# A change to a kernel

A Trainium2 kernel in Tile. Each change is traced through the code before it is run; then its result is given, and at the end why.

## The inputs

From the reference program:

~~~python
D_MODEL = 2048
BATCH = 1
SEQ = 512
DEPTH = 1
GRID_W = 64
CTX_LEN = 256
D_MIX = D_MODEL
D_S5 = D_MIX // 2
D_CONV = D_MIX - D_S5
S5_GROUP = 16
S5_GROUPS = D_S5 // S5_GROUP
S5_STATE = 64
N_DIR = 2
CONV_WIDTH = 3
D_IN = 2 * D_S5 + 4 * D_CONV
DEEPNORM_ALPHA = (2.0 * DEPTH) ** 0.25
DEEPNORM_BETA = (8.0 * DEPTH) ** -0.25
LN_EPS = 1e-6
DT_MIN = 1e-3
DT_MAX = 1e-1
kernel_name = 'hybrid_s5_shortconv_deepnorm_dit'
_drawn_inputs = setup_inputs
def setup_inputs(seed: int = 0) -> dict:
    key = jax.random.key(seed)
    ks = jax.random.split(key, 24)
    f32 = jnp.float32
    def nrm(k, shape, s):
        return s * jax.random.normal(k, shape, f32)
    s5_a = (DEPTH, N_DIR, S5_GROUPS, S5_STATE)
    s5_b = (DEPTH, N_DIR, S5_GROUPS, S5_STATE, S5_GROUP)
    s5_c = (DEPTH, N_DIR, S5_GROUPS, S5_GROUP, S5_STATE)
    n_idx = jnp.arange(S5_STATE, dtype=f32)
    return {
        'x': nrm(ks[0], (BATCH, SEQ, D_MODEL), 1.0),
        'c': nrm(ks[1], (BATCH, D_MODEL), 1.0),
        'ctx': nrm(ks[2], (BATCH, CTX_LEN, D_MODEL), 1.0),
        'c_ctx': nrm(ks[3], (D_MODEL,), 1.0),
        'w_ada': nrm(ks[4], (DEPTH, D_MODEL, 3 * D_MODEL), 0.5 * D_MODEL ** -0.5),
        'b_ada': nrm(ks[5], (DEPTH, 3 * D_MODEL), 0.02),
        'w_in': nrm(ks[6], (DEPTH, D_MODEL, D_IN), D_MODEL ** -0.5),
        's5_a_re': -0.5 + nrm(ks[7], s5_a, 0.01),
        's5_a_im': math.pi * n_idx + nrm(ks[8], s5_a, 0.01),
        's5_log_dt': jax.random.uniform(ks[9], (DEPTH, N_DIR, S5_GROUPS), f32,
                                        math.log(DT_MIN), math.log(DT_MAX)),
        's5_b_re': nrm(ks[10], s5_b, (2 * S5_GROUP) ** -0.5),
        's5_b_im': nrm(ks[11], s5_b, (2 * S5_GROUP) ** -0.5),
        's5_c_re': nrm(ks[12], s5_c, S5_STATE ** -0.5),
        's5_c_im': nrm(ks[13], s5_c, S5_STATE ** -0.5),
        's5_d': nrm(ks[14], (DEPTH, D_S5), 1.0),
        'w_glu': nrm(ks[15], (DEPTH, D_S5, D_S5), D_S5 ** -0.5),
        'b_glu': nrm(ks[16], (DEPTH, D_S5), 0.02),
        'conv_w': nrm(ks[17], (DEPTH, CONV_WIDTH, D_CONV), CONV_WIDTH ** -0.5),
        'conv_b': nrm(ks[18], (DEPTH, D_CONV), 0.02),
        'w_out': nrm(ks[19], (DEPTH, D_MIX, D_MODEL), DEEPNORM_BETA * D_MIX ** -0.5),
        'ln_g': 1.0 + nrm(ks[20], (DEPTH, D_MODEL), 0.02),
        'ln_b': nrm(ks[21], (DEPTH, D_MODEL), 0.02),
    }
def setup_inputs(seed=0):
    import zlib
    import numpy as np
    out = dict(_drawn_inputs(seed))
    spreads = {}
    factors = {'ctx': 64.0,
     'c_ctx': 64.0,
     'b_ada': 6.986,
     's5_a_re': 64.0,
     's5_a_im': 64.0,
     's5_log_dt': 64.0,
     's5_b_re': 64.0,
     's5_b_im': 64.0,
     's5_c_re': 64.0,
     's5_c_im': 64.0,
     'w_glu': 6.407,
     'b_glu': 64.0,
     'conv_b': 32.255,
     'ln_g': 8.265,
     'ln_b': 7.949}
    for name, (base, spread) in spreads.items():
        noise = np.random.default_rng([zlib.crc32(name.encode()), seed]).standard_normal(out[name].shape)
        drawn = base * np.exp(spread * noise) if base else spread * noise
        out[name] = __import__('jax').numpy.asarray(drawn.astype(out[name].dtype))
    for name, factor in factors.items():
        out[name] = (out[name] * factor).astype(out[name].dtype)
    return out
~~~

## The kernel

This version passes the check below. Parts that the changes do not touch are left out, as marked.

~~~python
import math
from contextlib import ExitStack
import concourse.bass as bass
import concourse.tile as tile
from concourse import mybir
from concourse._compat import with_exitstack
F32 = mybir.dt.float32
F32R = mybir.dt.float32r
I32 = mybir.dt.int32
AF = mybir.ActivationFunctionType
OP = mybir.AluOpType
P = 128
D = 2048
KT = 16
SEQ = 512
CTX = 256
L = 8
NCH = 64
NCX = 32
NU = NCH + NCX
NG = 64
H = 16
ALPHA = 2.0 ** 0.25
EPS = 1e-6
MAGIC = 12582912.0
class _Clock:
    def __init__(self):
        self.t = {"pe": 0.0, "dve": 0.0, "act": 0.0, "pool": 0.0, "sp": 0.0}
        self.hw = self.floor = self.bw = 0.0
        self.last = None
        self.wr, self.rd, self.who = {}, {}, {}
    @staticmethod
    def key(x):
        return getattr(x, "tensor", x).name
    def ready(self, *xs):
        return max(self.wr.get(self.key(x), 0.0) for x in xs)
    def free(self, x):
        k = self.key(x)
        return max(self.wr.get(k, 0.0), self.rd.get(k, 0.0))
class _Pool:
    def __init__(self, cm, clock):
        self._cm, self._c, self._rings, self._all = cm, clock, {}, []
    def __enter__(self):
        self._p = self._cm.__enter__()
        self._floor = self._c.floor
        return self
    def __exit__(self, *a):
        if a[0] is None:
            self._c.floor = max([self._c.floor] + [self._c.free(t) for t in self._all])
        return self._cm.__exit__(*a)
    def tile(self, shape, dt, name, tag=None, bufs=1):
        t = self._p.tile(shape, dt, name=name, tag=tag or name, bufs=bufs)
        ring = self._rings.setdefault(tag or name, [])
        ring.append(t)
        self._all.append(t)
        self._c.rd[self._c.key(t)] = self._c.free(ring.pop(0)) if len(ring) > bufs else self._floor
        return t
class _Timed:
    def __init__(self, engine, name, clock):
        self._e, self._n, self._c = engine, name, clock
# ... lines 61 to 77 left out
    def __getattr__(self, what):
        f = getattr(self._e, what)
        def call(*a, **k):
# ... lines 81 to 97 left out
            else:
                if e == "dve" and any(c.key(x) == c.last for x in ins):
                    start += 0.12
                end = start + self.cost(what, a)
# ... lines 102 to 119 left out
):
# ... lines 121 to 123 left out
    ve, ac = _Timed(nc.vector, "dve", clk), _Timed(nc.scalar, "act", clk)
    pe, gp, sp = _Timed(nc.tensor, "pe", clk), _Timed(nc.gpsimd, "pool", clk), _Timed(nc.sync, "sp", clk)
    def pool(**k):
        return _Pool(tc.tile_pool(**k), clk)
    base = ctx.enter_context(pool(name="base", bufs=1))
    dram = ctx.enter_context(tc.tile_pool(name="dram", bufs=1, space=bass.MemoryType.DRAM))
# ... lines 130 to 132 left out
    def spill(nm, shape):
        return [dram.tile(shape, F32, name=f"{nm}{i}") for i in range(8)]
# ... lines 135 to 139 left out
    def slot(name, dt=F32):
        return base.tile([P, SEQ], dt, name=name, tag="hk", bufs=32)
    def cslot(name, dt=F32):
        return hcp.tile([P, CTX], dt, name=name, tag="hc", bufs=32)
    ident = base.tile([P, P], F32, name="ident")
    ones = base.tile([P, P], F32, name="ones")
    cs = base.tile([P, KT, 32], F32, name="cs")
    ss = base.tile([P, KT, 2, 2], F32, name="ss")
    bss = base.tile([P, KT, 2], F32, name="bss")
    cvw = base.tile([P, 8, 3], F32, name="cvw")
    cvb = base.tile([P, 8], F32, name="cvb")
    bgl = base.tile([P, 8], F32, name="bgl")
    def tt(out, a, b, op, e=None):
        (e or ve).tensor_tensor(out, a, b, op=op)
    LA, SA = 7, 2
    raws, his = {}, {}
    items = []
    def pair():
        return [base.tile([P, 512], F32R, name=nm, tag=nm, bufs=3) for nm in ("whi", "wlo")]
    def add(src, consume, alloc=pair):
        items.append((src, consume, alloc))
    st = {"load": 0, "split": 0, "pos": 0}
    def load():
        j = st["load"]
        r = base.tile([P, 512], F32, name="raw", tag="raw", bufs=5)
        sp.dma_start(r, items[j][0])
        raws[j] = r
        st["load"] += 1
    def ahead(i):
        while st["load"] < min(i + LA + 1, len(items)) or st["split"] < min(i + SA + 1, len(items)):
            if st["split"] < min(i + SA + 1, st["load"]):
                j = st["split"]
                hi, lo = items[j][2]()
                r = raws.pop(j)
                ac.activation(hi, r, AF.Copy)
                tt(lo, r, hi.bitcast(F32), OP.subtract)
                his[j] = (hi, lo)
                st["split"] += 1
            else:
                load()
    gens, pend = [], []
    def later(t, fn):
        pend.append((t + 0.5, fn))
    def bg(slack=2.0):
        while True:
# ... lines 185 to 190 left out
            for g in list(gens):
                if ck["dve"] >= ck["pe"] + slack:
                    return
                try:
                    if next(g) != "stall":
                        moved = True
                        break
# ... lines 198 to 203 left out
    def until(cond):
        while not cond():
            yield "stall"
    def drain():
        while gens or pend:
            ck["pe"] += 0.5
            bg()
    def need(cond):
        while not cond():
            ck["pe"] += 0.5
            bg()
    def run_items(upto, idle=False):
        while st["pos"] < upto and (gens or pend or not idle):
            i = st["pos"]
            ahead(i)
            items[i][1](*his.pop(i))
            st["pos"] += 1
            bg()
    PW = prm.tile([P, 2, L, NG], F32, name="PW")
    MW = prm.tile([P, 2, 2, NG], F32, name="MW")
    MC = prm.tile([P, 2, 2, NG], F32, name="MC")
    MT = [prm.tile([P, 2, 2, NG], F32, name=f"MT{i}") for i in range(5)]
    dsk = prm.tile([P, 8, 2], F32, name="dsk")
    lam = prm.tile([P, 3, NG], F32, name="lam")
    eye16 = prm.tile([P, H], F32, name="eye16")
    def make_m(m, z):
        ve.tensor_copy(m[:, 0, 0], z[:, 0])
        ve.tensor_copy(m[:, 0, 1], z[:, 0])
        ve.tensor_copy(m[:, 1, 0], z[:, 1])
        ve.tensor_scalar(m[:, 1, 1], z[:, 1], -1.0, None, op0=OP.mult)
    def bc(ap, n):
        return ap.unsqueeze(1).to_broadcast([ap.shape[0], n] + list(ap.shape[1:]))
    def cmul(o, m, z, tmp):
        tt(tmp, m, bc(z, 2), OP.mult)
        tt(o, tmp[:, 0], tmp[:, 1, ::-1], OP.add)
    def s5_params(hp):
        ve.tensor_copy(eye16, ident[:, 0:H])
        for j in range(1, 4):
            tt(eye16, eye16, ident[:, 32 * j:32 * j + H], OP.add)
        are, aim, ldt = lam[:, 0], lam[:, 1], lam[:, 2]
        n = 0
        def tmp():
            nonlocal n
            n += 1
            return hp.tile([P, NG], F32, name=f"pt{n}", tag="pt", bufs=22)
        def ts(o, a, s1, s2, o1, o2=None):
            if o2 is None:
                ve.tensor_scalar(o, a, s1, None, op0=o1)
            else:
                ve.tensor_scalar(o, a, s1, s2, op0=o1, op1=o2)
        def stt(o, a, s, b, o1, o2):
            ve.scalar_tensor_tensor(o, a, s, b, op0=o1, op1=o2)
        def rnd(o, a, mul, off):
            ts(o, a, mul, off, OP.mult, OP.add)
            ts(o, o, MAGIC, None, OP.add)
            ts(o, o, MAGIC, None, OP.subtract)
        def exp(o, v):
            xc, k, r, y, m = tmp(), tmp(), tmp(), tmp(), tmp()
            ki = hp.tile([P, NG], I32, name=f"ki{n}", tag="ki", bufs=2)
            ts(xc, v, -87.0, 88.0, OP.max, OP.min)
            rnd(k, xc, 1.44269504088896341, 0.0)
            yield 0
            stt(r, k, -0.693359375, xc, OP.mult, OP.add)
            stt(r, k, 2.12194440e-4, r, OP.mult, OP.add)
            ts(y, r, 1.9875691500e-4, None, OP.mult)
            for cf in (1.3981999507e-3, 8.3334519073e-3, 4.1665795894e-2, 1.6666665459e-1, 0.5, 1.0):
                stt(y, y, cf, r, OP.add, OP.mult)
                yield 0
            ts(y, y, 1.0, None, OP.add)
            ts(k, k, 127.0, 8388608.0, OP.add, OP.mult)
            ve.tensor_copy(ki, k)
            tt(y, y, ki.bitcast(F32), OP.mult)
            ts(m, v, -87.0, None, OP.is_ge)
            tt(o, y, m, OP.mult)
        yield from until(lambda: st["pos"] > 18)
        dt, e, th = tmp(), tmp(), tmp()
        yield from exp(dt, ldt)
        yield 0
        tt(th, are, dt, OP.mult)
        yield from exp(e, th)
        yield 0
        tt(th, aim, dt, OP.mult)
        k, r, z, s, c = tmp(), tmp(), tmp(), tmp(), tmp()
        rnd(k, th, 0.636619772367581343, 0.0)
        stt(r, k, -1.5703125, th, OP.mult, OP.add)
        stt(r, k, -4.837512969970703125e-4, r, OP.mult, OP.add)
        stt(r, k, -7.54978995489188e-8, r, OP.mult, OP.add)
        tt(z, r, r, OP.mult)
        ts(s, z, -1.9515295891e-4, 8.3321608736e-3, OP.mult, OP.add)
        tt(s, s, z, OP.mult)
        stt(s, s, -1.6666654611e-1, z, OP.add, OP.mult)
        tt(s, s, r, OP.mult)
        tt(s, s, r, OP.add)
        ts(c, z, 2.443315711809948e-5, -1.388731625493765e-3, OP.mult, OP.add)
        tt(c, c, z, OP.mult)
        stt(c, c, 4.166664568298827e-2, z, OP.add, OP.mult)
        stt(c, c, -0.5, z, OP.add, OP.mult)
        ts(c, c, 1.0, None, OP.add)
        yield 0
        k2, k4, m1, m2, m3, sn, cn = (tmp() for _ in range(7))
        rnd(k2, k, 0.5, -0.25)
        stt(m1, k2, -2.0, k, OP.mult, OP.add)
        rnd(k4, k2, 0.5, -0.25)
        stt(m2, k4, -2.0, k2, OP.mult, OP.add)
        tt(m3, m1, m2, OP.mult)
        stt(m3, m3, -2.0, m1, OP.mult, OP.add)
        tt(m3, m3, m2, OP.add)
        ts(m2, m2, -2.0, 1.0, OP.mult, OP.add)
        ts(m3, m3, -2.0, 1.0, OP.mult, OP.add)
        ts(k2, m1, -1.0, 1.0, OP.mult, OP.add)
        tt(sn, s, k2, OP.mult)
        tt(k4, c, m1, OP.mult)
        tt(sn, sn, k4, OP.add)
        tt(cn, c, k2, OP.mult)
        tt(k4, s, m1, OP.mult)
        tt(cn, cn, k4, OP.add)
        tt(sn, sn, m2, OP.mult)
        tt(cn, cn, m3, OP.mult)
        yield 0
        pw = [hp.tile([P, 2, NG], F32, name=f"pw{i}", tag="pw", bufs=3) for i in range(3)]
        t4 = hp.tile([P, 2, 2, NG], F32, name="pt4")
        a1 = hp.tile([P, 2, NG], F32, name="a1")
        cf = hp.tile([P, 2, NG], F32, name="cf")
        tt(a1[:, 0], e, cn, OP.mult)
        tt(a1[:, 1], e, sn, OP.mult)
        M1 = hp.tile([P, 2, 2, NG], F32, name="M1")
        make_m(M1, a1)
        nr, dn, u1, u2 = tmp(), tmp(), tmp(), tmp()
        ts(nr, a1[:, 0], -1.0, None, OP.add)
        tt(dn, are, are, OP.mult)
        tt(u1, aim, aim, OP.mult)
        tt(dn, dn, u1, OP.add)
        ve.reciprocal(dn, dn)
        tt(u1, nr, are, OP.mult)
        tt(u2, a1[:, 1], aim, OP.mult)
        tt(u1, u1, u2, OP.add)
        tt(cf[:, 0], u1, dn, OP.mult)
        tt(u1, a1[:, 1], are, OP.mult)
        tt(u2, nr, aim, OP.mult)
        tt(u1, u1, u2, OP.subtract)
        tt(cf[:, 1], u1, dn, OP.mult)
        make_m(MC, cf)
        yield 0
        cmul(pw[2], M1, cf, t4)
        make_m(MW, pw[2])
        yield 0
        cur = pw[0]
        ve.memset(cur[:, 0], 1.0)
        ve.memset(cur[:, 1], 0.0)
        for i in range(8):
            gp.tensor_copy(PW[0:64, :, 7 - i, :], cur[0:64])
            gp.tensor_copy(PW[64:128, :, i, :], cur[64:128])
            if i == 0:
                cur = a1
            else:
                nx = pw[1 + i % 2]
                cmul(nx, M1, cur, t4)
                cur = nx
            yield 0
        for i in range(5):
            make_m(MT[i], cur)
            if i < 4:
                nx = pw[1 + i % 2]
                cmul(nx, MT[i], cur, t4)
                cur = nx
            yield 0
    def head():
        with pool(name="head", bufs=1) as hp, \
                pool(name="hps", bufs=1, space=bass.MemoryType.PSUM) as ps:
            c2 = hp.tile([P, KT, 2], F32, name="c2")
            sp.dma_start(c2, c2_in)
            jp = hp.tile([P, P], I32, name="jp")
            gp.iota(jp, pattern=[[1, P]], base=0, channel_multiplier=-1)
            ve.tensor_scalar(ident, jp, 0.0, None, op0=OP.is_equal)
            gp.memset(ones, 1.0)
            gp.memset(cs, 0.0)
            ac.activation(cs[:, :, 0:2], c2, AF.Silu)
            xt = {}
            def load_x(q):
                t = hp.tile([P, D], F32, name="xt", tag="wa", bufs=7)
                if q == 0:
                    for f in range(4):
                        sp.dma_start(t[:, f * 512:(f + 1) * 512], x_in[0:P, f * 512:(f + 1) * 512])
                    xt[q] = t
                    return
                sp.dma_start(t, x_in[q * P:(q + 1) * P] if q < 4 else ctx_in[(q - 4) * P:(q - 3) * P])
                xt[q] = t
            def load_ada(k, hf):
                t = hp.tile([P, D], F32, name="wa", tag="wa", bufs=7)
                (ac if k + hf == 0 else gp).dma_start(t, wada_ss[k, hf])
                return t.rearrange("p (k c) -> p k c", k=8)
            epst = hp.tile([P, 1], F32, name="epst")
            ve.memset(epst, EPS)
            ev = 0
            order = [(k, hf) for k in range(KT) for hf in range(2)]
            wa = {}
            nload = 0
            def ada_ahead(n):
                nonlocal nload
                while nload < min(n, len(order)):
                    wa[order[nload]] = load_ada(*order[nload])
                    nload += 1
            for q in range(6):
                load_x(q)
            acc = [ps.tile([P, 512], F32, name=f"acc{i}") for i in range(6)]
            aps = ps.tile([P, 512], F32, name="aps")
            cps = ps.tile([P, 512], F32, name="cps")
            for k in range(KT):
                if k < 14:
                    xl[k], xc[k] = slot("xl"), cslot("xc")
                else:
                    xl[k] = hp.tile([P, SEQ], F32, name=f"xl{k}")
                    xc[k] = hp.tile([P, CTX], F32, name=f"xc{k}")
            sts, rss = {}, {}
            def stats(q):
                stt = hp.tile([P, 4, 6], F32, name="bst", tag="bst", bufs=2)
                mv = hp.tile([P, 2], F32, name="mv", tag="mv", bufs=3)
                for f in range(4):
                    ve.bn_stats(stt[:, f], xt[q][:, f * 512:(f + 1) * 512])
                    yield
                ve.bn_aggr(mv, stt)
                sts[q] = mv
                rss[q] = rstd_a(hp, mv[:, 1:2], epst)
                yield
            def norm(q):
                t = xt[q]
                yield from rstd_b(rss[q], sts[q][:, 1:2])
                ve.tensor_scalar(t, t, sts[q][:, 0:1], rss[q][:, 3:4], op0=OP.subtract, op1=OP.mult)
            def turn(q):
                t = xt[q]
                for k4 in range(4):
                    b = acc[(4 * q + k4) % 6]
                    for k in range(4):
                        kk = k4 * 4 + k
                        pe.transpose(b[:, k * P:(k + 1) * P], t[:, kk * P:(kk + 1) * P], ident)
                    for k in range(4):
                        kk = k4 * 4 + k
                        dst = xl[kk][:, q * P:(q + 1) * P] if q < 4 else xc[kk][:, (q - 4) * P:(q - 3) * P]
                        ac.activation(dst, b[:, k * P:(k + 1) * P], AF.Copy)
            def ada(k, hf):
                w = wa.pop((k, hf))
                for j in range(8):
                    pe.matmul(aps[32 * (j % 4):32 * (j % 4) + 32, 0:256], cs[:, hf * 8 + j], w[:, j],
                              start=hf == 0 and j < 4, stop=hf == 1 and j > 3)
                ada_ahead(2 * k + hf + 8)
            def do_k(k, whi, wlo, ms):
                lh, ll, ch, cl = hhi[k], hlo[k], chi[k], clo[k]
                for m in ms:
                    wh, wl = whi[:, m * P:(m + 1) * P], wlo[:, m * P:(m + 1) * P]
                    la = acc[m]
                    ca = acc[4 + m // 2][:, (m % 2) * 256:(m % 2) * 256 + 256]
                    for n_, (w, a, b) in enumerate(((wh, lh, ch), (wh, ll, cl), (wl, lh, ch))):
                        first, last = k == 0 and n_ == 0, k == KT - 1 and n_ == 2
                        pe.matmul(la, w, a, start=first, stop=last)
                        pe.matmul(ca, w, b, start=first and m % 2 == 0, stop=last and m % 2 == 1,
                                  skip_group_check=True)
            hbox["do_k"] = do_k
            def combine(k):
                part = hp.tile([P, 256], F32, name="part", tag="part", bufs=2)
                ac.activation(part, aps[:, 0:256], AF.Copy)
                yield
                for f in range(2):
                    pe.transpose(cps[:, f * P:(f + 1) * P], part[:, f * P:(f + 1) * P], ident)
                s = ss[:, k]
                p4 = cps[:, 0:256].rearrange("p (f j m) -> p f m j", f=2, j=4)[:, :, 0:2]
                ve.tensor_reduce(s, p4, op=OP.add, axis=mybir.AxisListType.X)
                tt(s, s, bss[:, k].unsqueeze(2).to_broadcast([P, 2, 2]), OP.add)
                ve.tensor_scalar(s[:, 1], s[:, 1], 1.0, None, op0=OP.add)
                yield
            def modulate(k):
                hhi[k], hlo[k] = slot("hhi", F32R), slot("hlo", F32R)
                chi[k], clo[k] = cslot("chi", F32R), cslot("clo", F32R)
                for m, x, hi, lo in ((0, xl, hhi, hlo), (1, xc, chi, clo)):
                    sh, sc = ss[:, k, 0, m:m + 1], ss[:, k, 1, m:m + 1]
                    ac.activation(hi[k], x[k], AF.Identity, scale=sc, bias=sh)
                    ve.tensor_scalar(x[k], x[k], sc, sh, op0=OP.mult, op1=OP.add)
                    tt(lo[k], x[k], hi[k].bitcast(F32), OP.subtract)
            for _ in stats(0):
                pass
            ada_ahead(1)
            for q in range(6):
                todo = [norm(q)] + ([stats(q + 1)] if q < 5 else [])
                if q == 0:
                    for _ in todo.pop(0):
                        pass
                while todo:
                    for g in list(todo):
                        try:
                            next(g)
                        except StopIteration:
                            todo.remove(g)
                if q == 0:
                    ada_ahead(4)
                    sp.dma_start(bss, b_ss)
                    sp.dma_start(cvw, cv_w)
                    sp.dma_start(cvb, cv_b)
                    sp.dma_start(bgl, b_glu)
                    sp.dma_start(lam, lam_in)
                    sp.dma_start(dsk, dsk_in)
                if q == 5:
                    ada(0, 0)
                    ada(0, 1)
                    c = combine(0)
                    next(c)
                turn(q)
                if q == 2:
                    for _ in range(4):
                        load()
            halves = [(k, ms) for k in range(KT) for ms in ((0, 1), (2, 3))]
            pos = 0
            def half():
                nonlocal pos
                k, ms = halves[pos]
                ahead(k)
                do_k(k, *his[k], ms)
                pos += 1
                if ms[0] == 2:
                    his.pop(k)
                    st["pos"] += 1
                bg()
            for k in range(KT):
                if k > 0:
                    ada(k, 0)
                    if k > 1:
                        half()
                    ada(k, 1)
                    c = combine(k)
                    next(c)
                if k > 1:
                    half()
                if k == 0:
                    ahead(0)
                next(c)
                modulate(k)
            while pos < len(halves):
                half()
            drain()
            for m in range(4):
                put_u(m, acc[m], acc[4 + m // 2][:, (m % 2) * 256:(m % 2) * 256 + 256],
                      hp.tile([P, D], F32, name="ut", tag="wa", bufs=7))
    def rstd_a(pool, var, epst):
        sd = pool.tile([P, 4], F32, name="sd", tag="sd", bufs=3)
        ac.activation(sd[:, 0:1], var, AF.Sqrt, bias=epst)
        return sd
    def rstd_b(sd, var):
        ve.reciprocal(sd[:, 1:2], sd[:, 0:1])
        yield
        ve.tensor_scalar(sd[:, 2:3], var, EPS, sd[:, 1:2], op0=OP.add, op1=OP.mult)
        yield
        tt(sd[:, 2:3], sd[:, 2:3], sd[:, 1:2], OP.mult)
        yield
        ve.tensor_scalar(sd[:, 2:3], sd[:, 2:3], -0.5, 1.5, op0=OP.mult, op1=OP.add)
        yield
        tt(sd[:, 3:4], sd[:, 2:3], sd[:, 1:2], OP.mult)
        yield
    def put_u(m, lat, cx, t):
        t = t[:, :L * NU].rearrange("p (s c) -> p s c", s=L)
        ac.activation(t[:, :, 0:NCH], lat.rearrange("p (s c) -> p s c", s=L), AF.Copy)
        ve.tensor_copy(t[:, :, NCH:NU], cx.rearrange("p (s c) -> p s c", s=L))
        ac.dma_start(Ud[m].rearrange("s p c -> p s c"), t)
    hbox, OB = {}, {}
    for k in range(KT):
        add(w_u[k], None)
    for m in range(4, 8):
        box = {}
        for pc in range(4):
            def f(whi, wlo, m=m, pc=pc, box=box):
                if pc == 0:
                    box["l"], box["c"] = bank(), bank()
                mm3(box["l"], whi, wlo, pc * 4, 4, hhi, hlo, KT)
                mm3(box["c"][:, :CTX], whi, wlo, pc * 4, 4, chi, clo, KT)
                if pc == 3:
                    put_u(m, box["l"], box["c"][:, :CTX], cvp.tile([P, L * NU], F32, name="ut", tag="cvs"))
            add(w_m[m - 4, pc], f)
    def conv_items(i, idx):
        box = {}
        def fin(w, ps):
            if w == 0:
                v = cvp.tile([P, 512], F32, name="cvv", tag="cvv", bufs=2)
                ac.activation(v, ps, AF.Copy)
                box["v"] = v
            elif w == 1:
                s = cvp.tile([P, L * NU], F32, name="cvs", tag="cvs")[:, 0:640].rearrange("p (b c) -> p b c", c=NCH)
                box["s"] = s
                tt(s[:, 1:9], ps.rearrange("p (s c) -> p s c", s=L), box["v"].rearrange("p (s c) -> p s c", s=L), OP.mult)
                b0 = s[:, 0].rearrange("p (r c) -> p r c", c=8)
                b9 = s[:, 9].rearrange("p (r c) -> p r c", c=8)
                b1 = s[:, 1].rearrange("p (r c) -> p r c", c=8)
                b8 = s[:, 8].rearrange("p (r c) -> p r c", c=8)
                gp.memset(b0[:, :, 0:1], 0.0)
                gp.memset(b9[:, :, 7:8], 0.0)
                gp.tensor_copy(b0[:, :, 1:8], b8[:, :, 0:7])
                gp.tensor_copy(b9[:, :, 0:7], b1[:, :, 1:8])
                cv = cvp.tile([P, 512], F32, name="cvt", tag="cvt", bufs=2)
                box["cv"] = cv
                c3 = cv.rearrange("p (s c) -> p s c", s=L)
                ac.activation(c3, s[:, 1:9], AF.Identity, scale=cvw[:, i, 1:2], bias=cvb[:, i:i + 1])
                ve.scalar_tensor_tensor(c3, s[:, 0:8], cvw[:, i, 0:1], c3, op0=OP.mult, op1=OP.add)
                ve.scalar_tensor_tensor(c3, s[:, 2:10], cvw[:, i, 2:3], c3, op0=OP.mult, op1=OP.add)
            elif w == 2:
                tt(box["cv"], ps, box["cv"], OP.mult)
            else:
                z = cvp.tile([P, 512], F32, name="cvv", tag="cvv", bufs=2)
                ac.activation(z, ps, AF.Silu)
                cv = box["cv"]
                tt(cv, cv, z, OP.mult)
                later(clk.ready(cv), lambda: sp.dma_start(Od[i], cv))
        for w in range(4):
            for pc in range(4):
                def f(whi, wlo, w=w, pc=pc):
                    if pc == 0:
                        box["p"] = bank()
                    mm3(box["p"], whi, wlo, pc * 4, 4, hhi, hlo, KT)
                    if pc == 3:
                        fin(w, box["p"])
                add(w_m[idx + w, pc], f)
    for i in range(8):
        conv_items(i, 4 + 4 * i)
    box_z, box_g = {}, {}
    def z_items(m):
        for pc in range(4):
            def f(whi, wlo, pc=pc):
                if pc == 0:
                    box_z[m] = bank()
                mm3(box_z[m], whi, wlo, pc * 4, 4, hhi, hlo, KT)
                if pc == 3:
                    z = cvp.tile([P, 512], F32, name="cvv", tag="cvv", bufs=2)
                    ac.activation(z, box_z[m], AF.Silu)
                    later(clk.ready(z), lambda: sp.dma_start(Zd[m], z))
            add(w_m[36 + m, pc], f)
    def glu_items(m):
        for pc in range(2):
            def f(whi, wlo, pc=pc):
                if pc == 0:
                    box_g[m] = bank()
                    if m == 0:
                        need(lambda: 7 in OB["Glo"])
                    for n in ((0, 1) if m == 0 else (m + 1,) if m < 7 else ()):
                        OB["load_z"](n)
                    OB["load_oc"](m)
                mm3(box_g[m], whi, wlo, pc * 4, 4, OB["Ghi"], OB["Glo"], 8)
                if pc == 1:
                    sg = cvp.tile([P, 512], F32, name="cvt", tag="cvt", bufs=2)
                    ac.activation(sg, box_g[m], AF.Sigmoid, bias=bgl[:, m:m + 1])
                    t = cvp.tile([P, 512], F32, name="cvv", tag="cvv", bufs=2)
                    tt(t, OB["Ghi"][m].bitcast(F32), OB["Glo"][m].bitcast(F32), OP.add)
                    tt(t, t, sg, OP.mult)
                    tt(t, t, OB["zs"].pop(m), OP.mult)
                    ac.activation(OB["OSh"][m], t, AF.Copy)
                    tt(OB["OSl"][m], t, OB["OSh"][m].bitcast(F32), OP.subtract)
            add(w_glu[m, pc], f)
    for m in range(8):
        if m == 7:
            n_conv_a = len(items)
        z_items(m)
    for m in range(8):
        glu_items(m)
    n_in = len(items)
    kept, waiting = {}, set()
    def out_piece(k, b, q, box, whi, wlo):
        oh, ol = (OB["OSh"][k], OB["OSl"][k]) if k < 8 else (OB["OCh"][k - 8], OB["OCl"][k - 8])
        if k == 0:
            box[q] = bank(("mm", "bg")[b % 2])
        c = slice(q * P, (q + 1) * P)
        pe.matmul(box[q], oh[:, c], whi, start=k == 0, stop=False, skip_group_check=True)
        pe.matmul(box[q], oh[:, c], wlo, start=False, stop=False, skip_group_check=True)
        pe.matmul(box[q], ol[:, c], whi, start=False, stop=k == KT - 1, skip_group_check=True)
    for b in range(4):
        box = {}
        for k in range(KT):
            def f(whi, wlo, k=k, b=b, qs=range(4 if b < 3 else 2), box=box):
                if b == 3:
                    kept[k] = (whi, wlo)
                for q in qs:
                    out_piece(k, b, q, box, whi, wlo)
                if b == 0 and k < 8:
                    OB["oc_split"](k)
                if b < 3 and k % 2:
                    n = 8 * b + k // 2
                    OB["load_r"](n) if n < 16 else OB["load_ln"](n - 16)
                if k == KT - 1:
                    need(lambda: b in OB["gate_done"])
                    for q in qs:
                        waiting.add((q, b))
                        gens.append(OB['epi'](q, b, box[q]))
                        if b == 3:
                            gens.append(OB['final'](q))
            add(w_out[b, k], f, pair if b < 3 else lambda k=k: OB["keep"](k))
    head()
    cvp = ctx.enter_context(pool(name="cvp", bufs=1))
    mps = ctx.enter_context(pool(name="mps", bufs=1, space=bass.MemoryType.PSUM, reuse_waits="tile"))
    def mm3(o, whi, wlo, k0, nk, hi, lo, kt):
        for j in range(nk):
            k = k0 + j
            wh, wl = whi[:, j * P:(j + 1) * P], wlo[:, j * P:(j + 1) * P]
            for n_, (w, a) in enumerate(((wh, hi), (wh, lo), (wl, hi))):
                pe.matmul(o, w, a[k], start=k == 0 and n_ == 0, stop=k == kt - 1 and n_ == 2, skip_group_check=True)
    def bank(tag="mm", bufs=4):
        return mps.tile([P, 512], F32, name=tag, tag=tag, bufs=bufs)
    pp_cm = pool(name="pp", bufs=1, side="right")
    pp = pp_cm.__enter__()
    gens.append(s5_params(pp))
    run_items(32)
    drain()
    pp_cm.__exit__(None, None, None)
    hc_cm.__exit__(None, None, None)
    v_cm = pool(name="vst", bufs=1, side="right")
    V = v_cm.__enter__().tile([P, 65, 2, NG], F32, name="vst")
    s5_cm = pool(name="s5", bufs=1, side="right")
    s5 = s5_cm.__enter__()
    def flat(name, tag, n, bufs=1, size=None):
        return s5.tile([P, size or n], F32, name=name, tag=tag, bufs=bufs)[:, :n]
    def b_bar(i, raw, mul):
        t4 = flat("bt4", "t2", 512, size=1024).rearrange("p (w r g h) -> p w r g h", w=2, r=2, g=8)
        b4 = s5.tile([P, 2, 8, H], F32, name="bb", tag="bb")
        cmul4(b4, mul, raw, t4, i)
        return b4
    def cmul4(o, m, z, t4, i):
        for w in range(2):
            tt(t4[:, w], m[:, w, :, 8 * i:8 * i + 8].unsqueeze(3).to_broadcast([P, 2, 8, H]), z, OP.mult)
        tt(o, t4[:, 0], t4[:, 1, ::-1], OP.add)
    def load_uu(i):
        u = s5.tile([P, 8, NU], F32, name="uu", tag="uu", bufs=2)
        gp.dma_start(u, Ud[i].rearrange("s (h g) c -> (s h) g c", g=8))
        return u
    def load_par(src, i, nm):
        t = s5.tile([P] + list(src.shape[2:]), F32, name=nm, tag=nm, bufs=2 if nm == "cr" else 1)
        gp.dma_start(t, src[:, i])
        return t
    def outer(pw, i, terms, o, t1, op):
        def pz(r, z):
            a = pw[:, r, :, 8 * i:8 * i + 8].rearrange("p s g -> p g s").unsqueeze(3).to_broadcast([P, 8, L, H])
            return a, z.unsqueeze(2).to_broadcast([P, 8, L, H])
        tt(o, *pz(*terms[0]), OP.mult)
        yield 0
        tt(t1, *pz(*terms[1]), OP.mult)
        yield 0
        tt(o, o, t1, op)
        yield 0
    def tab(nm, tag):
        return flat(nm, tag, 1024).rearrange("p (g s h) -> p g s h", g=8, s=L)
    t_done, w_done, k_done, y_done, g_done = set(), set(), set(), set(), set()
    marks = {"tree": 1e9, "scan": False}
    def phase_w():
# ... lines 748 to 750 left out
        def turn(i, wr, wi):
            pbs = []
            for q in range(4):
                pb = bank("bg", 4)
                for g in range(2):
                    for r, w in enumerate((wr, wi)):
                        pe.transpose(pb[:, (2 * g + r) * P:(2 * g + r + 1) * P],
                                     w[:, 2 * q + g].rearrange("p s h -> p (s h)"), ident)
                pbs.append(pb)
            later(ck["pe"], lambda: t_done.add(i))
            later(clk.ready(*pbs), lambda: turn_out(i, pbs))
        def turn_out(i, pbs):
            wt = [flat("wt", t, 1024).rearrange("p (g c) -> p g c", g=8) for t in ("t8a", "t8b")]
            for q, pb in enumerate(pbs):
                p4 = pb.rearrange("p (g r c) -> p r g c", g=2, r=2)
                for r in range(2):
                    ac.activation(wt[r][:, 2 * q:2 * q + 2], p4[:, r], AF.Copy)
            wts[i] = wt
            later(clk.ready(*wt, uu[i]), lambda: states(i))
# ... lines 770 to 782 left out
        def states_out(i, pbs):
            cv = flat("cv", f"q{i % 2}", 512, size=1024).rearrange("p (c r g) -> p c r g", r=2, g=8)
            for q, p4 in enumerate(pbs):
                g0 = 8 * i + 2 * q
                vo = V[:, 1:65, :, g0:g0 + 2].rearrange("p c r g -> p g r c")
                co = cv[:, :, :, 2 * q:2 * q + 2].rearrange("p c r g -> p g r c")
                ac.activation(vo[0:64], p4[0:64, :, :, 0:NCH], AF.Copy)
                ac.activation(vo[64:128, :, :, ::-1], p4[64:128, :, :, 0:NCH], AF.Copy)
                ac.activation(co[0:64], p4[0:64, :, :, NCH:NU], AF.Copy)
                ac.activation(co[64:128, :, :, ::-1], p4[64:128, :, :, NCH:NU], AF.Copy)
            n = NCX
            cur = cv
# ... lines 795 to 830 left out
    def phase_scan():
        yield from until(lambda: ck["pe"] > marks["tree"])
        for c in range(64):
            ts = []
            for hf in range(2):
                g = slice(32 * hf, 32 * hf + 32)
                t4 = s5.tile([P, 2, 2, 32], F32, name=f"sc{hf}", tag=f"sc{hf}", bufs=2)
# ... lines 838 to 845 left out
    def phase_y():
        yield from until(lambda: ck["pe"] > marks["tree"])
        br, cr = {}, {}
        def prefetch(i):
            br[i] = load_par(bt_in, i, "br")
            cr[i] = load_par(ct_in, i, "cr")
        prefetch(0)
        PV = [flat(f"pv{d}", f"t9{'ab'[d]}", 1024).rearrange("p (r l g) -> p r l g", r=2, l=L) for d in range(2)]
        for d in range(2):
            for h in range(2):
                src = PW[64 * d:64 * d + 64]
                ac.activation(PV[d][64 * h:64 * h + 64], src[:, :, ::-1] , AF.Copy)
        bfw = []
        for i in range(2):
            bfw.append([s5.tile([P, 144], F32, name=f"{nm}{i}", tag=f"{nm}{i}") for nm in ("bf", "bw")])
# ... lines 861 to 863 left out
        def kern(i, vr, vi, bf, bw):
            kp = bank("bg", 4)
            k5 = kp[:, 0:480].rearrange("p (q c) -> p q c", q=2)
            for q in range(2):
                for part, (v, lw) in enumerate(((vr, bf), (vi, bw))):
                    for j in range(4):
                        g = 4 * q + j
                        o = k5[32 * j:32 * j + 32, q, 112 - 112 * part:240 - 112 * part]
                        pe.matmul(o, lw[:, g * H:g * H + 32], v[:, g].rearrange("p s h -> p (s h)"),
                                  start=q + part == 0, stop=q + part == 2, skip_group_check=True)
            later(ck["pe"], lambda: k_done.add(i))
            later(clk.ready(k5), lambda: kern_out(i, k5, vr, vi))
        def kern_out(i, k5, vr, vi):
            ks = flat("ks", "q2", 480, size=512).rearrange("p (q c) -> p q c", q=2)
            ac.activation(ks, k5, AF.Copy)
            for q in range(2):
                ve.scalar_tensor_tensor(ks[:, q, 112:128], eye16, dsk[:, i, q:q + 1], k5[:, q, 112:128],
                                        op0=OP.mult, op1=OP.add)
            ac.dma_start(Kd[i].rearrange("q p c -> p q c"), ks)
            later(clk.ready(Kd[i]), lambda: gens.insert(0, kern_in(i, vr, vi)))
        def kern_in(i, vr, vi):
# ... lines 885 to 895 left out
            for r in range(2):
                for d in range(2):
                    o = hxx[64 * r:64 * r + 64, d]
                    ac.activation(o[:, :, ::-1] if d else o, V[64 * d:64 * d + 64, 0:64, r, gs].rearrange("p c g -> p g c"),
                                  AF.Copy)
            later(clk.ready(tl, uu, hxx), lambda: outp(i, vr, vi, tl, uu, hxx))
        def outp(i, vr, vi, tl, uu, hxx):
            yp = bank("bg", 4)
            for g in range(8):
                o = yp[64 * (g % 2):64 * (g % 2) + 64, 128 * (g // 2):128 * (g // 2) + 128]
                ops = [(hxx[:, r, g], v[:, g].rearrange("p s h -> p (s h)")) for r, v in enumerate((vr, vi))]
                for n, (w, a) in enumerate(ops + [(uu[:, g, 0:NCH], tl[:, g])]):
                    pe.matmul(o, w, a, start=g < 2 and n == 0, stop=g > 5 and n == 2, skip_group_check=True)
            later(clk.ready(yp), lambda: y_out(i, yp))
            later(ck["pe"], lambda: y_done.add(i))
        def y_out(i, yp):
            if i > 0 and i - 1 not in g_done:
                later(ck["pe"] + 0.5, lambda: y_out(i, yp))
                return
            ys = flat("ys", "q3", 512)
            ac.activation(ys, yp, AF.Copy)
            later(clk.ready(ys), lambda: y_turn(i, ys))
        def y_turn(i, ys):
            yt = bank("bg", 4)
            for q in range(4):
                pe.transpose(yt[:, q * P:(q + 1) * P], ys[:, q * P:(q + 1) * P], ident)
            ud = flat("ud", "q3", 512)
            def fin():
                ac.activation(ud, yt, AF.Gelu_apprx_tanh)
                ac.dma_start(Gd[i], ud.rearrange("p (g c) -> p g c", g=8))
                g_done.add(i)
            later(clk.ready(yt), fin)
# ... lines 928 to 956 left out
    OSh = [ep.tile([P, SEQ], F32R, name=f"OSh{i}") for i in range(8)]
    OSl = [ep.tile([P, SEQ], F32R, name=f"OSl{i}") for i in range(8)]
    gate = ep.tile([P, D], F32, name="gate")
    def gslot(name):
        return ep.tile([P, SEQ], F32R, name=name, tag="gs", bufs=16)
    Ghi, Glo = {}, {}
    def g_load():
        ts = {}
        def ld(i):
            t = ep.tile([P, SEQ], F32, name="graw", tag="graw", bufs=2)
            sp.dma_start(t, Gd[i].rearrange("(t h) g c -> (h g) t c", t=L))
            ts[i] = (t, clk.ready(t))
# ... lines 969 to 971 left out
        for i in range(8):
            t, when = ts[i]
            yield from until(lambda: ck["pe"] > when)
            Ghi[i], Glo[i] = gslot("ghi"), gslot("glo")
            ac.activation(Ghi[i], t, AF.Copy)
            tt(Glo[i], t, Ghi[i].bitcast(F32), OP.subtract)
            if i + 2 < 8:
# ... lines 979 to 981 left out
    def gate_bg():
        ws = {}
        def ld(n):
            if n < 64:
                ws[n] = ep.tile([P, 512], F32, name="gw", tag="wk", bufs=12)
                gp.dma_start(ws[n], wada_g[n // 16, :, n % 16])
        yield from until(lambda: 7 in Glo and ck["pe"] >= clk.ready(Glo[7]))
        sp.dma_start(gate, bass.AP(tensor=b_g.tensor, offset=b_g.offset, ap=[[0, P], [1, D]]))
        for n in range(8):
            ld(n)
        for b in range(4):
            acc = ep.tile([P, 512], F32, name="gacc", tag="gacc")
            for k in range(KT):
# ... lines 995 to 1001 left out
                yield 0
            yield from until(lambda: ck["pe"] >= clk.ready(acc) + 2.0 and not waiting)
            p = (st["pos"] - n_in) // KT
            pb = bank("bg" if p < 0 else ("bg", "mm")[p % 2])
# ... lines 1006 to 1011 left out
    def keep(k):
        def one(h):
            n = 2 * k + h
            if n < 12:
                return ep.tile([P, 512], F32R, name="wk", tag="wk", bufs=12)
            if n < 20:
                return slot("wk", F32R)
            if n < 26:
                tag, p = (("graw", ep), ("zs", ep), ("cvv", cvp))[(n - 20) // 2]
                return p.tile([P, 512], F32R, name="wk", tag=tag, bufs=2)
            return base.tile([P, 512], F32R, name="wk", tag=("whi", "wlo")[h], bufs=3)
        return one(0), one(1)
    def load_z(m):
        zs[m] = ep.tile([P, SEQ], F32, name="zs", tag="zs", bufs=2)
        sp.dma_start(zs[m], Zd[m])
    def load_oc(m):
        OC[m] = slot("oc")
        sp.dma_start(OC[m], Od[m])
# ... lines 1030 to 1032 left out
    def oc_split(i):
        OCh[i], OCl[i] = gslot("och"), gslot("ocl")
        ac.activation(OCh[i], OC[i], AF.Copy)
        tt(OCl[i], OC[i], OCh[i].bitcast(F32), OP.subtract)
    run_items(n_in)
    R, lg, lb = {}, [], []
    def load_r(n):
        b, q = divmod(n, 4)
        R[q, b] = slot("res")
        sp.dma_start(R[q, b], x_in[q * P:(q + 1) * P, b * 512:(b + 1) * 512])
    def load_ln(n):
        lst, src = ((lg, ln_g), (lb, ln_b))[n % 2]
        b = n // 2
        t = slot("lnp")
        sp.dma_start(t, bass.AP(tensor=src.tensor, offset=src.offset + b * 512, ap=[[0, P], [1, 512]]))
        lst.append(t)
    bst = cvp.tile([P, 4, 4, 6], F32, name="obst")
    epst = cvp.tile([P, 1], F32, name="oeps")
    ve.memset(epst, EPS)
    def epi(q, b, ps):
        sl = slice(b * 512, (b + 1) * 512)
        t = cvp.tile([P, 512], F32, name="ept", tag="cvt", bufs=2)
        tt(t, ps, gate[:, sl], OP.mult)
        waiting.discard((q, b))
        yield 0
        ve.scalar_tensor_tensor(R[q, b], R[q, b], ALPHA, t, op0=OP.mult, op1=OP.add)
        ve.bn_stats(bst[:, q, b], R[q, b])
        yield 0
    def final(q):
        mv = cvp.tile([P, 2], F32, name="omv", tag="omv", bufs=2)
# ... lines 1063 to 1065 left out
        for _ in rstd_b(sd, mv[:, 1:2]):
            pass
        rs = sd[:, 3:4]
        nb = cvp.tile([P, 1], F32, name="onb", tag="onb", bufs=2)
# ... lines 1070 to 1096 left out
    def wtile(w, n):
        k, m = w.shape
        return asc(w.reshape(k // (P * n), n, P, m // P, P).transpose(3, 0, 2, 1, 4)).reshape(m // P, k // (P * n), P, n * P)
# ... lines 1100 to 1104 left out
    def hg(a, axis):
        a = np.moveaxis(a, axis, -1)
        a = a.reshape(a.shape[:-1] + (8, 8, H)).swapaxes(-1, -2).reshape(a.shape)
        return np.moveaxis(a, -1, axis)
# ... lines 1109 to 1120 left out
    def bpar(re, im, perm):
        t = np.stack([re[0], im[0]]).transpose(perm)
        return asc(t.reshape(P, 2, 8, 8, H).transpose(0, 2, 1, 3, 4))
# ... lines 1124 to 1150 left out
def kernel(**inputs):
# ... lines 1152 to 1158 left out
    for name, a in _layout(inputs).items():
        arrays[f"in_{name}_dram"] = a
        args.append(nc.dram_tensor(f"in_{name}_dram", a.shape, _mybir.dt.from_np(a.dtype), kind="ExternalInput").ap())
    args.append(nc.dram_tensor("out_0_dram", (SEQ, D), _mybir.dt.float32, kind="ExternalOutput").ap())
# ... lines 1163 to 1168 left out
~~~

## The check

Each version is built for the chip and then run in the instruction-level simulator with its race detector on. The run must end, and the outputs must be finite and agree with the reference within bounds. A version can fail by a data race, a semaphore race, a deadlock, NaN or inf, wrong values, a read of memory that it has not written, or a refusal by the build. The simulator fills memory that was never written with NaN and refuses most reads of bytes that still belong to an earlier tile. Tile gives a tile its slot at its first write; tiles of one tag take their slots in the order in which the code first writes them, while other ready work may be reordered; a deadlock over slots is found when the kernel is built.

## Change 1, to the kernel above

~~~diff
--- before.py
+++ after.py
@@ -405,6 +405,8 @@
                     nload += 1
             for q in range(6):
                 load_x(q)
+            for _ in range(3):
+                load()
             acc = [ps.tile([P, 512], F32, name=f"acc{i}") for i in range(6)]
             aps = ps.tile([P, 512], F32, name="aps")
             cps = ps.tile([P, 512], F32, name="cps")
@@ -439,7 +441,10 @@
                     for k in range(4):
                         kk = k4 * 4 + k
                         dst = xl[kk][:, q * P:(q + 1) * P] if q < 4 else xc[kk][:, (q - 4) * P:(q - 3) * P]
-                        ac.activation(dst, b[:, k * P:(k + 1) * P], AF.Copy)
+                        if q == 5 and k % 2:
+                            ve.tensor_copy(dst, b[:, k * P:(k + 1) * P])
+                        else:
+                            ac.activation(dst, b[:, k * P:(k + 1) * P], AF.Copy)
             def ada(k, hf):
                 w = wa.pop((k, hf))
                 for j in range(8):
@@ -500,15 +505,16 @@
                     sp.dma_start(bgl, b_glu)
                     sp.dma_start(lam, lam_in)
                     sp.dma_start(dsk, dsk_in)
-                if q == 5:
+                if q == 4:
                     ada(0, 0)
                     ada(0, 1)
                     c = combine(0)
                     next(c)
+                if q == 5:
+                    next(c)
                 turn(q)
-                if q == 2:
-                    for _ in range(4):
-                        load()
+                if q == 3:
+                    ahead(0)
             halves = [(k, ms) for k in range(KT) for ms in ((0, 1), (2, 3))]
             pos = 0
             def half():
@@ -531,9 +537,7 @@
                     next(c)
                 if k > 1:
                     half()
-                if k == 0:
-                    ahead(0)
-                next(c)
+                    next(c)
                 modulate(k)
             while pos < len(halves):
                 half()
~~~

### Trace

1. The hunks in diff order.
   - (a) After the six `load_x(q)` calls, three `load()` calls are added: tag `raw`, 5 buffers, items 0 to 2.
   - (b) In `turn`, for q == 5 and odd k, the copy from an `acc` bank to `xc[kk]` moves from `ac.activation` to `ve.tensor_copy`.
   - (c) `ada(0, 0)`, `ada(0, 1)`, `combine(0)` and the first `next(c)` move from q == 5 to q == 4. The second `next(c)` for k = 0 goes to q == 5, before `turn(5)`. The four `load()` calls at q == 2 go away, and `ahead(0)` is placed after `turn(3)`.
   - (d) In the main k loop, `if k == 0: ahead(0)` and the unconditional `next(c)` go away. A `next(c)` is added at the indentation of `half()`, so it lies under `if k > 1:`.

2. Hunk (a): do the loads and `ahead(0)` fit the 5 `raw` slots? Three loads put items 0 to 2 in slots 0 to 2. At q == 3, `ahead(0)` runs `while st["load"] < 8 or st["split"] < 3`. With load = 3 and split = 0, the test `st["split"] < min(3, 3)` holds, so items 0, 1 and 2 are split first, into 3 pairs of `whi`/`wlo` (bufs=3). Then items 3 to 7 are loaded: items 3 and 4 take slots 3 and 4, and items 5 to 7 take the slots of items 0 to 2, whose readers (the `AF.Copy` and the subtract) were already issued. Item sources `w_u[k]` are added before `head()` is called, so `items` holds them. The pairs are consumed by `half()` later, in order. The counts fit.

3. Hunk (b): is a Vector read of PSUM into an SBUF tile legal, and can it collide with the ScalarE reads of the same bank? The source is fp32 in PSUM, a single tensor input, and the destination is an fp32 SBUF tile, so the operands are legal. In `turn(5)`, each bank `b` is read by ScalarE for k = 0, 2 and by VectorE for k = 1, 3. The Trainium skill's PSUM page says that two engines reading one bank × quadrant together raise a collision, reads against reads included. Here `b` is one tile, and Tile serializes any same-bank pair of two engines within a tensor, which settles that. The columns written in `xc[kk]` are `(q - 4) * P` = 128 to 256, and every kk from 0 to 15 still gets a writer: even k by ScalarE, odd k by VectorE.

4. Hunk (c): are the weights present when `ada(0, *)` runs at q == 4? `ada_ahead(1)` precedes the q loop and `ada_ahead(4)` runs at q == 0, so `wa[(0,0)]` and `wa[(0,1)]` exist. Each `ada` call then runs `ada_ahead(2 * k + hf + 8)`, so 8 and then 9 tiles are requested. Tag `wa` has 7 slots: x0 to x5 take 6, wa0 the seventh, wa1 to wa4 follow x0 to x3, wa5 follows wa0, wa6 follows wa1, and wa7 and wa8 follow x4 and x5.

5. Does that ring close a cycle, now that wa7 and wa8 are issued before `turn(4)` and `turn(5)` read x4 and x5? The DMA for wa7 on the Pool queue waits for the readers of x4. Those are PE transposes, which need `norm(4)` on VectorE and `ident`, both without pending Pool work. wa8 waits for x5 in the same way, through `norm(5)` and `turn(5)`. The `ada(0, *)` matmuls need only wa0, wa1 and `cs`, and wa1 waits on `turn(0)`. No edge from x4 or x5 leads back to wa7 or wa8.

6. `combine(0)`: its first `next` copies `aps` to `part`; its second, at q == 5, transposes into `cps` and writes `ss[:, 0]` by `ve.tensor_reduce(s, p4, ...)`. `bss`, read by the following add, was loaded at q == 0. `modulate(0)` comes afterwards in the k loop, so k = 0 has its scale and shift.

7. Hunk (d), run by hand. For k = 0 the `if k > 0:` block and the `if k > 1:` block are both skipped, and `modulate(0)` reads `ss[:, 0]`, written in step 6. For k = 2: `ada(2, 0)`, `half()`, `ada(2, 1)`, `c = combine(2)`, `next(c)`, `half()`, `next(c)`, `modulate(2)`. The second `next(c)` writes `ss[:, 2]` first. k = 15 goes the same way and writes `ss[:, 15]`.

8. For k = 1, is the second `next(c)` reached? `if k > 0:` is true: `ada(1, 0)` and `ada(1, 1)` run, `c = combine(1)`, and one `next(c)` runs as far as the first `yield`. At that point only `ac.activation(part, aps[:, 0:256], AF.Copy)` has been issued. `if k > 1:` is false, so `half()` and the new `next(c)` are both skipped. `modulate(1)` follows at once. At k = 2 the name `c` is rebound, and the remainder of `combine(1)` never runs.

9. Does any other printed line write `ss[:, 1]`? `ss = base.tile([P, KT, 2, 2], ...)` is allocated without a memset; `gp.memset(cs, 0.0)` clears `cs`, another tile. The printed writers are `s = ss[:, k]` inside `combine`, each for its own k. So `ss[:, 1]` holds bytes that nothing wrote. `modulate(1)` reads them: `sh, sc = ss[:, k, 0, m:m + 1], ss[:, k, 1, m:m + 1]` goes into `ac.activation(hi[k], x[k], AF.Identity, scale=sc, bias=sh)` and into the `tensor_scalar` after it. Lines 61 to 119 are partly left out, but they concern timing and the kernel's opening; the missing trip lies in printed control flow.

10. The consequence: the scale and shift for model channels 128 to 255, latent and context alike, come from never-written SBUF, which the simulator fills with NaN. `hhi[1]`, `hlo[1]`, `chi[1]` and `clo[1]` depend on those bytes and feed the accumulations over k in `do_k` and `mm3` that read them. No ordering can avoid this, because no writer exists.

11. Weighing. The loads, the PSUM copy and the moved `ada(0)` close on their lines. The `next(c)` under `if k > 1:` leaves k = 1 without its modulation, on every schedule. The first event is a read of never-written bytes of `ss`. The forecast is a failure by the unwritten read.

Verdict before the run: it reads memory that it has not written, or goes out of bounds (chance of passing: 2 in 100).

### Result

The version read memory that it had not written, or went out of bounds.

~~~text
RuntimeError: Attempt to read data for sbuf tensor ss_111 (id: 9) accessed memory that's uninitialized
~~~

## Trying a fix

Step 8 found this fault, and step 9 the missing writer. The message's tensor `ss_111` is `ss`; 111 is the build's own label. Only k = 1 lacks its second `next(c)`; guarding that call by `k > 0` restores it and spares the finished k = 0.

~~~diff
--- before.py
+++ after.py
@@ -538,4 +538,5 @@
                 if k > 1:
                     half()
+                if k > 0:
                     next(c)
                 modulate(k)
~~~

Every k from 1 to 15 now advances `combine(k)` twice before `modulate(k)`, and k = 0 does so inside the q loop, so all of `ss` is written. No tile or slot is added. What remains is a fault that the early stop hid, for example in the split PSUM copies; step 3 found none there, so a pass is likely. Chance of passing: 91 in 100.

The patched version passed the check.

The patched version passed, so the second advance of `combine(1)` was the whole fault that the check saw; it was not run on a chip. The patch cures it and gives up no part of the change: the early loads, the split copies of `turn(5)`, the moved `ada(0, *)` and `ahead(0)` at q == 3 all stay. None of them is proven alone. The tries guessed at no left-out line.

## Why change 1 failed

The deciding rule, that a read of never-written memory fails, comes from the check's text. In the original kernel an unconditional `next(c)` before `modulate(k)` protected this place. A chip would be harmed too (not run): no printed instruction computes those scales and shifts, so channels 128 to 255 would be modulated by leftover SBUF bytes.

The trace in hindsight. The forecast was right, and by the true cause. Step 8 decided it, by running k = 1 by hand; step 9 showed that no other printed line writes `ss[:, 1]`. Step 2's slots 0 to 4 and its loads up to item 7 recount correctly. Step 9 set aside the left-out lines 61 to 119 as concerning timing and the opening, which is an inference from their surroundings; the message confirms the unwritten tile. Step 3's `tensor_copy` on odd k and step 2's `ahead(0)` at q == 3 stand unchanged in the patched version, so the simulator accepts them there; that settles nothing about the chip.

To carry over. When a change moves the first trip of a generator out of a loop and guards the remaining `next` calls, count the `next` calls for each early k, and check that the write after the `yield` still runs before its reader.
